# A change to a kernel

A Trainium2 kernel in raw Bass. Each change is traced through the code before it is run; then its result is given, and at the end why.

## The inputs

From the reference program:

~~~python
D_MODEL = 1024
BATCH = 1
SEQ = 256
DEPTH = 2
N_MIXERS = 2
HEAD_DIM = 64
N_HEADS = D_MODEL // HEAD_DIM
N_KV = 4
GQA = N_HEADS // N_KV
ROT_DIM = HEAD_DIM // 4
ROPE_THETA = 500000.0
NORM_EPS = 1e-6
Q_W = N_HEADS * HEAD_DIM
KV_W = N_KV * HEAD_DIM
CMP_LEN = 32
CMP_STRIDE = 16
CMP_HID = 4 * HEAD_DIM
SEL_BLOCK = 64
SEL_COUNT = 8
WINDOW = 256
NSA_Q_BLOCK = 32
NSA_IN = 2 * Q_W + 6 * KV_W + 3 * N_HEADS
MOBA_BLOCK = 256
MOBA_TOPK = 3
MOBA_Q_BLOCK = 8
MOBA_IN = 2 * Q_W + 2 * KV_W
N_A = (DEPTH + 1) // 2
N_B = DEPTH // 2
DEPTH_2 = 1
FFN_HIDDEN = 2816
FFN_RESIDUAL_WEIGHT = 0.5
MLA_HEADS = 8
MLA_NOPE_DIM = 64
MLA_ROPE_DIM = 32
MLA_V_DIM = 64
Q_LORA_RANK = 192
KV_LORA_RANK = 128
ROPE_THETA_2 = 10000.0
MAX_POS_OFFSET = 1024
FOX_HEADS = 8
FOX_HEAD_DIM = 64
FOX_WIDTH = FOX_HEADS * FOX_HEAD_DIM
FOX_BF_MIN = 1.0
FOX_BF_MAX = 6.0
MLA_WIDTH = MLA_HEADS * MLA_V_DIM
Q_BLOCK = 128
RMS_EPS = 1e-6
IN_WIDTH = sum(IN_SPLIT_SIZES)
_drawn_inputs = setup_inputs
def setup_inputs(seed=0):
    out = dict(first_inputs(seed))
    for name, value in second_inputs(seed + 1).items():
        if name != "x":
            out[name + "_2"] = value
    return out
def setup_inputs(seed=0):
    import zlib
    import numpy as np
    out = dict(_drawn_inputs(seed))
    spreads = {}
    factors = {'norm_g': 8.0,
     'ada_b': 5.153,
     'nsa_q_norm': 8.0,
     'nsa_k_norm': 8.0,
     'nsa_cmp_pe': 7.2,
     'nsa_cmp_b1': 8.0,
     'nsa_gate_b': 8.0,
     'moba_q_norm': 8.0,
     'moba_k_norm': 8.0,
     'ffn1_norm_2': 6.582,
     'mix_norm_2': 8.0,
     'mla_q_lat_norm_2': 8.0,
     'mla_kv_lat_norm_2': 22.754,
     'mla_q_nope_gain_2': 22.884,
     'mla_q_rope_gain_2': 27.446,
     'mla_k_nope_gain_2': 21.895,
     'mla_k_rope_gain_2': 32.736,
     'fox_q_gain_2': 8.0,
     'fox_k_gain_2': 8.0,
     'b_gate_2': 64.0,
     'ffn2_norm_2': 25.868}
    for name, (base, spread) in spreads.items():
        noise = np.random.default_rng([zlib.crc32(name.encode()), seed]).standard_normal(out[name].shape)
        drawn = base * np.exp(spread * noise) if base else spread * noise
        out[name] = __import__('jax').numpy.asarray(drawn.astype(out[name].dtype))
    for name, factor in factors.items():
        out[name] = (out[name] * factor).astype(out[name].dtype)
    return out
~~~

## The kernel

This version passes the check below. Parts that the changes do not touch are left out, as marked.

~~~python
import numpy as np
import concourse.bass as bass
from concourse import mybir
from concourse.alu_op_type import AluOpType as ALU
from contextlib import ExitStack
F32, F32R, I32 = mybir.dt.float32, mybir.dt.float32r, mybir.dt.int32
ACT = mybir.ActivationFunctionType
AX = mybir.AxisListType
P = 128
D = 1024
S = 256
TT = S // P
KT = D // P
HD = 64
NH, NKV = 16, 4
# ... lines 16 to 20 left out
CPAD = 32
# ... lines 22 to 27 left out
EPS = 1e-6
NEG, FLOOR = -1e30, -1e29
UNIT = 1024
Z_FIRST = 5
NRAW, NSPLIT = 7, 4
# ... lines 33 to 45 left out
    ada = lambda i, n0, n1: units_of([(f"ada{i}_{n}", KT, 512, False) for n in range(n0, n1)])
# ... lines 47 to 53 left out
    nsa = (in_turn(one("nsa_z0") + one("nsa_z1"), a[:8]) + a[8:14] + out[0:1] + a[14:18] + out[1:2] + a[18:22]
           + out[2:3] + a[22:] + out[4:6] + out[3:4] + out[6:])
# ... lines 56 to 67 left out
    units, at = [], 0
# ... lines 69 to 73 left out
    at, out = 0, {}
# ... lines 75 to 84 left out
ROT = 16
# ... lines 86 to 116 left out
    def at(self, key=0):
        return self.sem, self.values[key] if self.counted else 0
# ... lines 119 to 123 left out
    def wait_ge(self, sem, value):
        if self.met.get(sem.name, 0) < value:
            self.eng.wait_ge(sem, value)
            self.met[sem.name] = value
class Rehearsal:
    def then_inc(self, sem, by):
        return self
    def wait_ge(self, sem, value):
        return self
# ... lines 133 to 137 left out
def program(nc, wts, cols_d, rows_d, const_d, pos_d, gate_bias_d, x_d, out_d):
    units, _ = unit_list()
    of, size = {}, {}
    for u, (name, _, _, n, _, kt, _) in enumerate(units):
        of.setdefault(name, []).append(u)
        size[name] = (kt, n)
    split = [u for u in range(len(units)) if units[u][4]]
    place = {u: i for i, u in enumerate(split)}
    ctx = ExitStack()
    with ctx:
        def sb(name, shape, dt=F32, on=ctx):
            return on.enter_context(nc.sbuf_tensor(name, shape, dt))
# ... lines 150 to 154 left out
        w_hi = [sb(f"w_hi{i}", [P, UNIT], F32R) for i in range(NSPLIT)]
        w_lo = [sb(f"w_lo{i}", [P, UNIT], F32R) for i in range(NSPLIT)]
        x = sb("x", [P, TT, D])
        h_hi, h_lo = (sb(n, [P, KT, S], F32R) for n in ("h_hi", "h_lo"))
        scr = sb("scr", [P, TT, D])
        cols, rows, const = sb("cols", [P, NCOLS]), sb("rows", [P, NROWS]), sb("const", [P, NCONST])
        pos = sb("pos", [P, NANG], I32)
        ada = sb("ada", [P, 2, 3 * KT])
        cond = sb("cond", [P, KT])
        stats = sb("stats", [P, 1012])
        tmp = [sb(f"tmp{i}", [P, 512]) for i in range(2)]
        banks = [ctx.enter_context(nc.psum_tensor(f"bank{i}", [P, 512], F32)) for i in range(8)]
        pairs = [(banks[0], banks[1]), (banks[2], banks[3]), (banks[4], banks[5])]
# ... lines 168 to 189 left out
        minus_half = stat(2 * NH)
        fox_q_gain = stat(1)
        rs_head = stat(TT)
        halves, norm_ms, norm_rs = ([stat(n) for _ in range(5)] for n in (2 * TT, TT, TT))
# ... lines 194 to 202 left out
        gate_row = sb("gate_row", [P, D], on=mix)
# ... lines 204 to 213 left out
        o_hi, o_lo = (qs[:, :, :].rearrange("p (k i) s -> p i k s", i=2)[:, i, :, :] for i in range(2))
        mix.close()
        ffn1 = ExitStack()
        ffn_a = {1: [sb(f"a1_{n}", [P, FT, S], F32R, on=ffn1) for n in ("hi", "lo")]}
# ... lines 218 to 235 left out
        ffn_a[2] = [sb(f"a2_{n}", [P, FT, S], F32R, on=ffn2) for n in ("hi", "lo")]
# ... lines 237 to 242 left out
        const_in, cols_in, pos_in, rows_in, x_in, bias0_in, bias1_in, out_stored = (
            signal(n, 16) for n in ("const_in", "cols_in", "pos_in", "rows_in", "x_in", "gate_bias0_in",
                                    "gate_bias1_in", "out_stored"))
        rounded, rested, streamed = (signal(n) for n in ("w_rounded", "w_rested", "w_streamed"))
# ... lines 247 to 251 left out
        ada_scaled, ada_summed, ada_mac, ada_turned, ada_cols, ada_done, gate_row_done = (
            signal(n) for n in ("ada_scaled", "ada_summed", "ada_mac", "ada_turned", "ada_cols", "ada_done",
                                "gate_row_done"))
        x_scaled = signal("x_scaled")
        squared, norm_mean, norm_power, diag_done, x_turned, modulated, h_rounded, h_rested = (
            signal(n) for n in ("squared", "norm_mean", "norm_power", "diag_done", "x_turned", "modulated",
                                "h_rounded", "h_rested"))
        hn_copied, hn_squared, hn_summed, hn_power, hn_scaled, hn_roped, heads_turned, heads_placed, mix_placed = (
            signal(n) for n in ("hn_copied", "hn_squared", "hn_summed", "hn_power", "hn_scaled", "hn_roped",
                                "heads_turned", "heads_placed", "mix_placed"))
# ... lines 262 to 267 left out
        c_turned, pc_done, kc_rounded = signal("c_turned"), signal("pc_done"), signal("kc_rounded")
        gate_biased, gate_tanh, gates_turned, gates_done, z_tanh, z_done, v_done = (
            signal(n) for n in ("gate_biased", "gate_tanh", "gates_turned", "gates_done", "z_tanh", "z_done",
                                "v_done"))
        m_scored, m_reduced = signal("m_scored"), signal("m_reduced")
        scored, masked, shifted, exped, divided, p_turned, p_copied, valued = (
            signal(n) for n in ("scored", "masked", "shifted", "exped", "divided", "p_turned", "p_copied", "valued"))
        o_gated, o_rounded, o_rested, o_evicted, o_summed, o_turned, heads_rounded = (
            signal(n) for n in ("o_gated", "o_rounded", "o_rested", "o_evicted", "o_summed", "o_turned",
                                "heads_rounded"))
        y_gated, x_added, silu_done, act_done, act_turned, a_rounded, a_rested = (
            signal(n) for n in ("y_gated", "x_added", "silu_done", "act_done", "act_turned", "a_rounded", "a_rested"))
# ... lines 280 to 308 left out
        NB = NKV * NCMP
# ... lines 310 to 345 left out
        def head_items(w, scale, v0, kt0):
            return [dict(q=lambda t, h=h: q2_t[0:w, h, t * P:(t + 1) * P], k=lambda n, h=h: k2_t[0:w, h, 0:n],
                         v=lambda j, h=h: tokv2[:, j, v0 + h * HD:v0 + (h + 1) * HD], scale=scale,
                         out=o_acc[(h % 2) * HD:(h % 2 + 1) * HD, :], gate=None, first=True, last=True, cmp=None,
                         close=kt0 + h // 2 if h % 2 else None, st=[stat(TT) for _ in range(4)])
                    for h in range(8)]
        mix_items = head_items(FK, 1.0, 512, 4) + head_items(MQ, MQ ** -0.5, 0, 0)
        parts = ((0, QL), (QL, KVL), (QL + KVL, MR))
# ... lines 354 to 359 stand in the diff
            w = Lane(e)
            def linear(name, pair, lhs, ready, tokens_out, free, k0=0):
                hi, lo = lhs
                kts, n = size[name]
                pb, k = pairs[pair], 0
                for j, u in enumerate(of[name]):
                    m, wh, wl = units[u][2], w_hi[place[u] % NSPLIT], w_lo[place[u] % NSPLIT]
                    w.wait_ge(*rounded.at(u))
                    w.wait_ge(*rested.at(u))
                    for kk in range(m):
                        for at in ready(k0 + k + kk):
                            w.wait_ge(*at)
                    if j == 0:
                        for at in free:
                            w.wait_ge(*at)
                    for t in range(TT if tokens_out else 0):
                        for kk in range(m):
                            xs = [z[:, k0 + k + kk, t * P:(t + 1) * P] for z in (hi, lo)]
                            ws = [z[:, kk * n:(kk + 1) * n] for z in (wh, wl)]
                            for i, (q, p) in enumerate(((0, 0), (0, 1), (1, 0))):
                                mm = e.matmul(pb[t][:, 0:n], xs[q], ws[p], start=(k + kk == 0 and i == 0),
                                              stop=(k + kk == kts - 1 and i == 2))
                        mm.then_inc(*streamed((u, t)))
                    for kk in range(0 if tokens_out else m):
                        for b in range(n // P):
                            o = pb[b // 2][:, (b % 2) * S:(b % 2) * S + S]
                            xs = [z[:, k0 + k + kk, :] for z in (hi, lo)]
                            ws = [z[:, kk * n + b * P:kk * n + (b + 1) * P] for z in (wh, wl)]
                            for i, (p, q) in enumerate(((0, 0), (0, 1), (1, 0))):
                                mm = e.matmul(o, ws[p], xs[q], start=(k + kk == 0 and i == 0 and b % 2 == 0),
                                              stop=(k + kk == kts - 1 and i == 2 and (b % 2 == 1 or b == n // P - 1)),
                                              skip_group_check=True)
                    if not tokens_out:
                        mm.then_inc(*streamed((u, 1)))
                    k += m
                    yield j
            def whole(steps):
                for _ in steps:
                    pass
            def turn(bank, pieces):
                w.wait_ge(*const_in.at())
                for o, src in pieces:
                    mm = e.transpose(bank[0:int(np.prod(src.shape[1:])), o:o + src.shape[0]], src, ident)
                return mm
            def ada_columns(c, bank, free):
                acc, n = ada_acc[(c // 2 if c < 4 else c) % 2], c % 6
                w.wait_ge(*const_in.at())
                w.wait_ge(*(ada_mac if c < 4 else ada_summed).at((c, KT - 1)))
                w.wait_ge(*free)
                if n < 4:
                    for j in range(4):
                        mm = e.matmul(bank[:, j:j + 1], acc[:, j * P:(j + 1) * P], ones[:, 0:1], start=True, stop=True)
                else:
                    mm = e.matmul(bank[:, :], ones, acc[:, :], start=True, stop=True)
                mm.then_inc(*ada_turned(c))
            def norm_turns(i, free):
                for kp in range(KT // 2):
                    b = turned_x(i, kp)
                    for t in range(TT):
                        w.wait_ge(*x_scaled.at((i, kp // 2, t)))
                    w.wait_ge(*(free[kp] if kp < 3 or i == 0 else modulated.at((i, 0))))
                    turn(b, [(kk * S + t * P, scr[:, t, (2 * kp + kk) * P:(2 * kp + kk + 1) * P])
                             for kk in range(2) for t in range(TT)]).then_inc(*x_turned((i, kp)))
            def plain_turns(i, kps, stage, free):
                for kp in kps:
                    b = banks[4 + kp % 3]
                    for tt in range(TT):
                        w.wait_ge(*x_added.at((stage, kp // 2, tt)))
                    w.wait_ge(*(free[kp] if kp < 3 else h_rested.at((i, 1))))
# ... lines 429 to 435 stand in the diff
                w.wait_ge(*free)
                c0 = int(name[-1]) * 512 + p2 * 2 * P
                turn(bank, [((pp * TT + tt) * P, tokq[:, tt, c0 + pp * P:c0 + (pp + 1) * P])
                            for pp in range(2) for tt in range(TT)]).then_inc(*heads_turned((name, p2)))
            def k_turns(name, br, bank, free):
                w.wait_ge(*hn_roped.at((name, 1, len(hn[name]["parts"]) - 1)))
                w.wait_ge(*hn_scaled.at((name, 1, len(hn[name]["parts"]) - 1)))
                w.wait_ge(*free)
                turn(bank, [((g2 * TT + tt) * P, tokk[:, tt, br * S + g2 * P:br * S + (g2 + 1) * P])
                            for g2 in range(2) for tt in range(TT)]).then_inc(*heads_turned((name, br)))
            def compress_up(i, bank, free):
                k = 0
                for u in of[f"cmp_w1_{i}"]:
# ... lines 449 to 453 left out
                    for kk in range(m):
                        for j in range(2):
                            mm = e.matmul(bank[:, j * P:j * P + NB], r[:, kk * 256 + j * P:kk * 256 + (j + 1) * P],
                                          flat[i][:, k + kk, :], start=(k + kk == 0 and j == 0),
                                          stop=(k + kk == CJ - 1 and j == 1), skip_group_check=True)
                    mm.then_inc(*cmp_used(u))
                    k += m
                    yield k
            def compress_down(i, bank, free):
# ... lines 463 to 465 left out
                for j in range(2):
                    mm = e.matmul(bank[:, 0:HD], hid[:, i, j, :, :].rearrange("p g n -> p (g n)"),
                                  w2[:, j * HD:(j + 1) * HD], start=(j == 0), stop=(j == 1))
                mm.then_inc(*cmp_down(i))
            def compressed_scores(tt, banks_, free):
                for at in (heads_placed.at(("nsa_q1", 1)), kc_placed.at(), *free):
                    w.wait_ge(*at)
                for h in range(NH):
                    g, c0 = 2 * (h // 8) + h % 2, h % 8 * 2 * CPAD
                    mm = e.matmul(banks_[h // 8][:, c0:c0 + 2 * CPAD].rearrange("p (a n) -> p a n", a=2),
                                  qs[:, h, tt * P:(tt + 1) * P], kc_hl[:, :, g * CPAD:(g + 1) * CPAD], start=True,
                                  stop=True)
                mm.then_inc(*c_scored(tt))
            def compressed_turns(tt, bank, free):
                w.wait_ge(*c_exped.at((tt, 1)))
                w.wait_ge(*free)
                turn(bank, [(r * P, scr[:, tt, 512 + r * P:512 + (r + 1) * P])
                                for r in range(4)]).then_inc(*c_turned(tt))
# ... lines 484 to 629 left out
            for k in compress_up(1, banks[2], gelu_done.at((0, 1))):
                if k == 8:
                    w.wait_ge(*kc_doubled.at())
                    w.wait_ge(*kc_normed.at())
                    turn(banks[5], [(0, kc2[:, :, :].rearrange("p a d -> p (a d)"))]).then_inc(*kc_turned())
# ... lines 635 to 666 left out
            o_two = lambda s: lambda k: [o_rounded.at((s, k // 2)), o_rested.at((s, k // 2))]
            outs = [linear("nsa_out0", 1, (o_hi, o_lo), o_two("nsa"), True, [z_done.at(("nsa_z1", 1))]),
                    linear("nsa_out1", 2, (o_hi, o_lo), o_two("nsa"), True, [exped.at(("nsa", 7, 1, 1))])]
            def nsa_hook(i):
                if i == 0:
                    compressed_turns(1, banks[0], gate_row_done.at(4))
                if i == 1:
                    ada_columns(5, banks[0], pc_done.at(1))
                if i in (4, 6, 8):
                    next(outs[0])
                if i in (4, 6, 8, 10):
                    ada_columns(4 + i // 2, banks[0], o_gated.at(("nsa", i // 2 - 2)))
                if i in (9, 10):
                    next(outs[1])
# ... lines 681 to 709 stand in the diff
            outs2 = [linear("moba_out0", 1, (o_hi, o_lo), o_two("moba"), True, [z_done.at(("moba_z1", 1))]),
                     linear("moba_out1", 0, (o_hi, o_lo), o_two("moba"), True,
                            [o_gated.at(("moba", 3)), o_evicted.at(("moba", 3))])]
            def moba_hook(i):
                if i == 1:
                    ada_columns(10, banks[0], z_done.at(("moba_z0", 1)))
                if i in (3, 4, 5):
                    next(outs2[0])
# ... lines 718 to 729 left out
            def feed_forward(f, i, p0, stage, free, up_free):
                a_hi, a_lo = ffn_a[f]
                def act_turns(n):
# ... lines 733 to 735 left out
                    w.wait_ge(*(a_rested.at((f, n - 3)) if n > 2 else h_rested.at((i, (3, 5, 7)[n]))))
# ... lines 737 to 850 left out
        def scalar(e):
            w = Lane(e)
            ahead = [0]
            def rounds(u, more=NSPLIT - 1):
                while ahead[0] <= min(u + more, len(units) - 1):
                    v = ahead[0]
                    ahead[0] += 1
                    if v in place:
                        i, c = place[v], units[v][2] * units[v][3]
                        w.wait_ge(*fetched[v % NRAW].at(v))
                        if i >= NSPLIT:
                            w.wait_ge(*streamed.at((split[i - NSPLIT], 1)))
                        e.activation(w_hi[i % NSPLIT][:, 0:c], raw[v % NRAW][:, 0:c],
                                     ACT.Copy).then_inc(*rounded(v))
            def copy(out, src, **more):
                return e.activation(out, src, ACT.Copy, **more)
            def square_half(i, t, j, *after):
                for at in after:
                    w.wait_ge(*at)
                w.wait_ge(*squared.now())
                e.activation(squares[:, t, :], x[:, t, j * 512:(j + 1) * 512], ACT.Square, scale=D ** -0.5,
                             accum_out=halves[i][:, j * TT + t:j * TT + t + 1]).then_inc(*squared((i, t, j)))
            def norm_scales(i, *after):
                w.wait_ge(*norm_power.at(i))
                for at in after:
                    w.wait_ge(*at)
                for j in range(2):
                    for t in range(TT):
                        half = slice(j * 512, (j + 1) * 512)
                        copy(scr[:, t, half], x[:, t, half], scale=norm_rs[i][:, t:t + 1]).then_inc(*x_scaled((i, j, t)))
            def norm_rounds(i, kps=range(KT // 2), scale=None):
                for kp in kps:
                    k = 2 * kp
                    if i < 2:
                        v = tmp[kp % 2][:, :].rearrange("p (k t) -> p k t", k=2)
                        w.wait_ge(*modulated.at((i, kp)))
                        copy(h_hi[:, k:k + 2, :], v).then_inc(*h_rounded((i, k), (i, k + 1)))
                    else:
                        for kk in range(2):
                            w.wait_ge(*cols_in.at())
                            w.wait_ge(*x_turned.at((i, kp)))
                            copy(h_hi[:, k + kk, :], turned_x(i, kp)[:, kk * S:(kk + 1) * S],
                                 scale=scale[:, k + kk:k + kk + 1]).then_inc(*h_rounded((i, k + kk)))
            def head_squares(name, *after):
# ... lines 895 to 898 left out
                for tt in range(TT):
                    w.wait_ge(*streamed.at((of[name][-1], tt)))
                    if name.startswith("fox"):
                        w.wait_ge(*rs_headed.at())
                    e.activation(by_head(squares[:, tt, 0:c], d), by_head(h["pair"][tt][:, 0:c], d), ACT.Square,
                                 scale=rs_head[:, tt:tt + 1] if name.startswith("fox") else
                                 d ** -0.5).then_inc(*hn_squared((name, tt)))
            def head_copies(name, dst, *after):
# ... lines 907 to 910 left out
                for tt in range(TT):
                    w.wait_ge(*streamed.at((of[name][-1], tt)))
                    copy(dst(tt), by_head(h["pair"][tt][:, 0:c], d)).then_inc(*hn_copied((name, tt)))
                for tt in range(TT):
                    w.wait_ge(*hn_copied.at((name, tt)))
                    e.activation(by_head(squares[:, tt, 0:c], d), dst(tt), ACT.Square,
                                 scale=d ** -0.5).then_inc(*hn_squared((name, tt)))
            def q_places(name, gain, p2, bank):
# ... lines 919 to 921 left out
                for i, here in enumerate(HALVES):
                    copy(qs[here, h:h + 4, :].rearrange("p (k i) s -> p i k s", i=2)[:, i, :, :],
                         bank[here, :].rearrange("p (k s) -> p k s", k=2),
                         scale=col(gain)[here, :]).then_inc(*heads_rounded((name, p2, i)))
            def k_places(name, gain, br, bank):
                w.wait_ge(*heads_turned.at((name, br)))
                for i, here in enumerate(HALVES):
                    for there in HALVES:
                        copy(kh[there, :, br, :].rearrange("p (k i) s -> p i k s", i=2)[:, i, :, :],
                             bank[here, :].rearrange("p (k s) -> p k s", k=2),
                             scale=col(gain)[here, :]).then_inc(*heads_rounded((name, br, i)))
            def scale_chunk(c, j):
# ... lines 934 to 936 left out
                for kk in range(units[u][2]):
# ... lines 938 to 941 left out
                    copy(ada_acc[c % 2][:, :] if k == 0 else src, src,
                         scale=cond[:, k:k + 1]).then_inc(*ada_scaled((c, k)))
            def z_half(name, pair, i):
                v = tmp[i]
                w.wait_ge(*streamed.at((of[name][-1], 1)))
                if i == 0:
                    w.wait_ge(*dve_free_tmp(name))
# ... lines 949 to 955 stand in the diff
                    for x in range(2 if i < n else 0):
                        if i:
                            w.wait_ge(*valued.at((s, i - 1, x)))
                        w.wait_ge(*scored.at((s, i, x, 0)))
                        e.activation(soft_t[x][:, 0:2 * S], banks[4 + x][:, :], ACT.Exp,
                                     scale=HD ** -0.5).then_inc(*exped((s, i, x, 0)))
                        w.wait_ge(*scored.at((s, i, x, 1)))
                        e.activation(soft_t[x][:, 2 * S:3 * S], banks[6][:, x * S:(x + 1) * S], ACT.Exp,
                                     scale=HD ** -0.5).then_inc(*exped((s, i, x, 1)))
                    hook(i, 0)
                    pr = slots[s][i - 2]["close"] if 0 <= i - 2 < n else None
                    if pr is not None:
                        w.wait_ge(*o_gated.at((s, pr)))
                        copy(o_hi[:, 2 * pr:2 * pr + 2, :], gated[:, :, :]).then_inc(*o_rounded((s, pr)))
                    hook(i, 1)
            def attention(s, items, sm, pt, hook):
                n = len(items)
                for i in range(n + 6):
                    hook(i, 0)
                    if 0 <= i - 6 < n and items[i - 6]["close"] is not None:
                        pr = items[i - 6]["close"]
                        w.wait_ge(*valued.at((s, i - 6)))
                        copy(o2_hi[:, pr, :], o_acc).then_inc(*o_rounded((s, pr)))
                    if 0 <= i - 4 < n:
# ... lines 980 to 983 left out
                        copy(pt[j % 2][:, :], banks[6][:, 0:3 * P]).then_inc(*p_copied((s, j)))
                    hook(i, 1)
                    if 0 <= i - 1 < n:
                        j = i - 1
                        m, it = sm[j % 4], items[j]
                        _, ng, su, _ = it["st"]
                        w.wait_ge(*shifted.at((s, j)))
                        for t, (c0, c1) in enumerate(((0, P), (P, 3 * P))):
                            e.activation(m[:, c0:c1], m[:, c0:c1], ACT.Exp, bias=ng[:, t:t + 1], scale=it["scale"],
                                         accum_out=su[:, t:t + 1]).then_inc(*exped((s, j, t)))
                    hook(i, 2)
            def residual(s, names, i, squares_free=None, gain=None):
                for j, name in enumerate(names):
                    for step, u in enumerate(of[name]):
                        rounds(u)
                        if gain is not None and j == 1 and step == 1:
                            norm_rounds(i, (0, 1), gain)
                    for tt in range(TT if squares_free else 0):
                        square_half(i, tt, j, squares_free, x_added.at((s, j, tt)))
# ... lines 1003 to 1068 left out
            for j, u in enumerate(of["nsa_vsvw"]):
                rounds(u)
                if j == 1:
                    w.wait_ge(*cmp_down.at(1))
                    w.wait_ge(*zeroed.at(2))
                    for g in range(NKV):
                        gs = slice(g * CPAD, (g + 1) * CPAD)
                        copy(vc[gs, g, :], banks[6][gs, 0:HD]).then_inc(*vc_done(g))
# ... lines 1077 to 1080 left out
            for tt in range(TT):
                w.wait_ge(*streamed.at((of["nsa_vsvw"][-1], tt)))
                copy(tokv[:, tt, :, 0:HD], by_head(pairs[1][tt][:, :], HD)).then_inc(*v_done(("nsa", tt)))
# ... lines 1084 to 1090 left out
            def compressed_weights(tt):
                w.wait_ge(*c_shifted.at(tt))
                dst = scr[:, tt, 512:1024].rearrange("p (r g a n) -> p g r a n", r=4, g=2, a=2)
                for gp in range(2):
                    e.activation(dst[:, gp, :, :, :],
                                 scr[:, tt, gp * S:(gp + 1) * S].rearrange("p (r a n) -> p r a n", r=4, a=2),
                                 ACT.Exp, scale=HD ** -0.5).then_inc(*c_exped((tt, gp)))
            def compressed_copy(tt, bank):
                w.wait_ge(*c_turned.at(tt))
# ... lines 1100 to 1112 left out
            def nsa_hook(i, step):
                if step == 0 and i == 0:
                    compressed_copy(1, banks[0])
                    z_half("nsa_z1", 1, 0)
                    z_half("nsa_z1", 1, 1)
                if step == 1 and i < 8:
                    for k in (2 * i, 2 * i + 1):
                        scale_chunk(6 + k // 4, k % 4)
                if step == 1 and i in (2, 4, 6):
                    rounds(of["nsa_out0"][i // 2 - 1], 0)
# ... lines 1123 to 1131 stand in the diff
            for u in of["moba_q1"]:
                rounds(u)
            head_squares("moba_q1", hn_summed.at(("moba_q0", 1)))
            for u in of["moba_kv"]:
                rounds(u)
            for tt in range(TT):
                w.wait_ge(*streamed.at((of["moba_kv"][-1], tt)))
                copy(tokv[:, tt, 0:NKV, 0:HD], by_head(pairs[1][tt][:, S:2 * S], HD)).then_inc(*v_done(("moba", tt)))
            head_squares("moba_kv", hn_summed.at(("moba_q1", 1)))
# ... lines 1141 to 1169 left out
            def feed_forward(f, i, p0):
                a_hi, _ = ffn_a[f]
# ... lines 1172 to 1296 left out
        def vector(e):
            w = Lane(e)
            ahead = [0]
            def rests(u, more=NSPLIT - 2):
                while ahead[0] <= min(u + more, len(units) - 1):
                    v = ahead[0]
                    ahead[0] += 1
                    if v in place:
                        i, c = place[v], units[v][2] * units[v][3]
                        w.wait_ge(*rounded.at(v))
                        e.tensor_tensor(w_lo[i % NSPLIT][:, 0:c], raw[v % NRAW][:, 0:c],
                                        w_hi[i % NSPLIT][:, 0:c].bitcast(F32), ALU.subtract).then_inc(*rested(v))
# ... lines 1309 to 1312 left out
            def norm_means(i):
                for t in range(TT):
                    for j in range(2):
                        w.wait_ge(*squared.at((i, t, j)))
                e.scalar_tensor_tensor(norm_ms[i], halves[i][:, 0:TT], EPS, halves[i][:, TT:2 * TT], ALU.add,
                                       ALU.add).then_inc(*norm_mean(i))
# ... lines 1319 to 1325 left out
            def norm_modulates(i, kps=range(KT // 2)):
                sc, sh = ada[:, i, KT:2 * KT], ada[:, i, 0:KT]
                def rest(kp):
                    w.wait_ge(*h_rounded.at((i, 2 * kp)))
                    e.tensor_tensor(h_lo[:, 2 * kp:2 * kp + 2, :], tmp[kp % 2][:, :].rearrange("p (k t) -> p k t", k=2),
                                    h_hi[:, 2 * kp:2 * kp + 2, :].bitcast(F32),
                                    ALU.subtract).then_inc(*h_rested((i, 2 * kp), (i, 2 * kp + 1)))
                for kp in kps:
                    w.wait_ge(*ada_done.at((i, kp // 2)))
                    w.wait_ge(*x_turned.at((i, kp)))
                    if kp > 1:
                        w.wait_ge(*h_rested.at((i, 2 * kp - 3)))
                    for kk in range(2):
                        k = 2 * kp + kk
                        mod = e.tensor_scalar(tmp[kp % 2][:, kk * S:(kk + 1) * S],
                                              turned_x(i, kp)[:, kk * S:(kk + 1) * S], sc[:, k:k + 1],
                                              sh[:, k:k + 1], ALU.mult, ALU.add)
                    mod.then_inc(*modulated((i, kp)))
                    if kp != kps[0]:
                        rest(kp - 1)
                rest(kps[-1])
# ... lines 1347 to 1414 left out
            def residual(s, names, p0, scale, *after, norm=None):
                for at in after:
                    w.wait_ge(*at)
                for j, name in enumerate(names):
                    for step_, u in enumerate(of[name]):
                        rests(u)
                        if norm and j == 1 and step_ == 1:
                            norm_rests(*norm, range(KT // 2))
                    for tt in range(TT):
                        o, b = x[:, tt, j * 512:(j + 1) * 512], pairs[p0[j]][tt]
                        w.wait_ge(*streamed.at((of[name][-1], tt)))
                        if scale is None:
                            if j:
                                w.wait_ge(*x_added.at((s, 0, tt)))
                            e.tensor_tensor(tmp[tt][:, :], b[:, :], gate_row[:, j * 512:(j + 1) * 512],
                                            ALU.mult).then_inc(*y_gated((s, j, tt)))
                            w.wait_ge(*y_gated.at((s, j, tt)))
                            e.tensor_tensor(o, o, tmp[tt][:, :], ALU.add).then_inc(*x_added((s, j, tt)))
                        else:
                            e.scalar_tensor_tensor(o, b[:, :], scale, o, ALU.mult,
                                                   ALU.add).then_inc(*x_added((s, j, tt)))
# ... lines 1436 to 1517 left out
                        e.tensor_scalar(ng, mx, -it["scale"], None, ALU.mult).then_inc(*shifted((s, j)))
# ... lines 1519 to 1671 left out
            def compressed_shift(tt):
# ... lines 1673 to 1693 left out
                e.tensor_tensor(sv, sv, bcast(c_mx[tt].unsqueeze(2), [P, NH, CPAD]),
                                ALU.subtract).then_inc(*c_shifted(tt))
# ... lines 1696 to 1728 left out
            def nsa_hook(i, step_):
# ... lines 1730 to 1732 left out
                if step_ == 0 and i == 1:
                    z_products("nsa_z1", 1, 1, 0)
                    z_products("nsa_z1", 1, 1, 1)
                if step_ == 1 and i == 2:
                    ada_column(5, banks[0])
                if step_ == 1 and i in (4, 6, 8, 10):
                    ada_column(4 + i // 2, banks[0])
                if step_ == 1 and i in (3, 5, 7):
                    rests(of["nsa_out0"][i // 2 - 1], 0)
# ... lines 1742 to 1751 stand in the diff
                rests(u)
                if j == 0:
                    head_sums("moba_q0")
                if j == 3:
                    head_scales("moba_q0")
            for j, u in enumerate(of["moba_kv"]):
                rests(u)
                if j == 0:
                    head_sums("moba_q1")
# ... lines 1761 to 1793 left out
            residual("moba", ["moba_out0", "moba_out1"], (1, 0), None, gate_row_done.at(11), z_done.at(("moba_z1", 1)),
                     norm=(2, col("ffn1")))
            def feed_forward(f, i, p0):
                a_hi, a_lo = ffn_a[f]
                def act_rests(n):
                    b = banks[4 + (n + 1) % 3]
                    w.wait_ge(*a_rounded.at((f, n)))
                    e.scalar_tensor_tensor(a_lo[:, 2 * n:2 * n + 2, :], b[:, :].rearrange("p (k t) -> p k t", k=2), 1.0,
                                           a_hi[:, 2 * n:2 * n + 2, :].bitcast(F32), ALU.mult,
                                           ALU.subtract).then_inc(*a_rested((f, n)))
# ... lines 1804 to 1951 left out
        def gpsimd(e):
# ... lines 1953 to 1957 left out
            def rope(v, cs, sn, n, dim, done, key, *after):
# ... lines 1959 to 1969 left out
                e.tensor_tensor(v, a1, a2, ALU.add).then_inc(*done(key))
                w.wait_ge(*done.at(key))
            def power(out, ms, done, *after):
# ... lines 1973 to 1977 left out
                e.tensor_tensor(out, ms, minus_half[:, 0:ms.shape[1]], ALU.pow).then_inc(*done)
            def norm(i):
                w.wait_ge(*norm_mean.at(i))
                w.wait_ge(*filled.at())
                e.tensor_tensor(norm_rs[i], norm_ms[i], minus_half[:, 0:TT], ALU.pow).then_inc(*norm_power(i))
# ... lines 1983 to 1989 left out
            def sum_chunk(c, j):
                u = of[f"ada{c // 6}_{c % 6}"][j]
                acc = ada_acc[c % 2][:, :]
                for kk in range(units[u][2]):
# ... lines 1994 to 1997 left out
                    if k:
                        e.tensor_tensor(acc, acc, raw[u % NRAW][:, kk * 512:(kk + 1) * 512],
                                        ALU.add).then_inc(*ada_summed((c, k)))
            e.memset(minus_half, -0.5).then_inc(*filled())
# ... lines 2002 to 2009 left out
            power(kc_rs, kc_ms, kc_power(), kc_squared.at())
            head_ropes("nsa_q0", 0)
            rope(kc2[:, 0:1, 0:16], table(cs1, TT), table(sn1, TT), 1, 16, hn_roped, "kc", kc_normed.at())
            e.tensor_copy(kc2[:, 1, :], kc2[:, 0, :]).then_inc(*kc_doubled())
            head_power("nsa_q1")
            head_ropes("nsa_q0", 1)
            head_ropes("nsa_q1")
# ... lines 2017 to 2023 stand in the diff
            head_ropes("moba_q0", 1)
            head_power("moba_kv")
            head_ropes("moba_q1")
            head_ropes("moba_kv")
            for c in range(10, 12):
                for j in range(4):
                    sum_chunk(c, j)
            norm(2)
            w.wait_ge(*streamed.at((of["ffn1_down1"][-1], 1)))
# ... lines 2033 to 2042 left out
            def fox_tails(name, src, one, sums):
                for tt in range(TT):
                    v, cu = heads(src, tt, FK), decay[:, 2, tt, :].unsqueeze(2)
                    w.wait_ge(*sums_done.at())
                    w.wait_ge(*streamed.at((of["ffn1_down1"][-1], 1)))
# ... lines 2048 to 2068 left out
        def sync(e):
            w = Lane(e)
            def fetch(u):
                _, _, m, n, _, _, at = units[u]
# ... lines 2073 to 2107 left out
        for engine in (tensor, scalar, vector, gpsimd, sync):
# ... lines 2109 to 2120 left out
    pairs = head_order()
# ... lines 2122 to 2129 left out
    halves = lambda name, m: out.update({f"{name}{j}": m[:, j * 512:(j + 1) * 512] for j in range(2)})
# ... lines 2131 to 2165 left out
    units, total = unit_list()
    mats = chunk_arrays(a)
    out = np.empty((P, total), np.float32)
    for name, k, m, n, _, _, at in units:
# ... lines 2170 to 2193 left out
    pair = lambda gain: column(ones(ROT), gain[ROT:], ones(ROT), gain[ROT:])
# ... lines 2195 to 2215 left out
    at = np.arange(NKV)[:, None] * CPAD + np.arange(NCMP)[None, :]
# ... lines 2217 to 2233 left out
~~~

## The check

Each version is built for the chip and then run in the instruction-level simulator with its race detector on. The run must end, and the outputs must be finite and agree with the reference within bounds. A version can fail by a data race, a semaphore race, a deadlock, NaN or inf, wrong values, a read of memory that it has not written, or a refusal by the build. The simulator fills memory that was never written with NaN and refuses most reads of bytes that still belong to an earlier tile.

## Change 1, to the kernel above

~~~diff
--- before.py
+++ after.py
@@ -354,6 +354,8 @@
         lat_ms, lat_rs = stat(TT * 3), stat(TT * 3)
         lat_v = (tmp[0], tmp[1], tmp[0])
         lat_cols = ((0, P, col("q_lat")[:, 0:1]), (P, QL - P, col("q_lat")[:, 1:2]), (QL, KVL, col("kv_lat")))
+        def turned_tile(t, kp):
+            return banks[((6, 7), (4, 5))[t][kp // 2]], kp % 2 * S
         def turned_x(i, kp):
             return banks[4 + (kp if i == 0 else kp % 3)]
         def tensor(e):
@@ -429,7 +431,7 @@
                     turn(b, [(kk * S + t * P, x[:, t, (2 * kp + kk) * P:(2 * kp + kk + 1) * P])
                              for kk in range(2) for t in range(TT)]).then_inc(*x_turned((i, kp)))
             def h_of(i):
-                return lambda k: [h_rounded.at((i, k)), h_rested.at((i, k))]
+                return lambda k: [z.at((i, k, 1) if i == 1 else (i, k)) for z in (h_rounded, h_rested)]
             def q_turns(name, p2, bank, free):
                 w.wait_ge(*hn_roped.at((name, 1, 0)))
                 w.wait_ge(*hn_scaled.at((name, 1, 0)))
@@ -681,29 +683,57 @@
             pair_attention("nsa", [v_done.at(("nsa", 1)), pc_done.at(1), zeroed.at(3)],
                            [[m_reduced.at(("nsa", 23)), c_masked.at(1)], [m_reduced.at(("nsa", 23)), pc_done.at(0)],
                             lambda pr: ada_cols.at(5 + pr) if pr else gate_row_done.at(5)], nsa_hook)
-            next(outs[0])
-            next(outs[1])
-            next(outs[1])
+            def tile_products(name, j, t, pair, lhs, ready, *free):
+                (hi, lo), (kts, n), u = lhs, size[name], of[name][j]
+                m, k, wh, wl = units[u][2], units[u][1], w_hi[place[u] % NSPLIT], w_lo[place[u] % NSPLIT]
+                w.wait_ge(*rounded.at(u))
+                w.wait_ge(*rested.at(u))
+                for at in free:
+                    w.wait_ge(*at)
+                for kk in range(m):
+                    for at in ready(k + kk, t):
+                        w.wait_ge(*at)
+                    xs = [z[:, k + kk, t * P:(t + 1) * P] for z in (hi, lo)]
+                    ws = [z[:, kk * n:(kk + 1) * n] for z in (wh, wl)]
+                    for i, (q, p) in enumerate(((0, 0), (0, 1), (1, 0))):
+                        mm = e.matmul(pairs[pair][t][:, 0:n], xs[q], ws[p], start=(k + kk == 0 and i == 0),
+                                      stop=(k + kk == kts - 1 and i == 2))
+                mm.then_inc(*streamed((u, t)))
+            def tile_turns(t, free):
+                for kp in range(KT // 2):
+                    w.wait_ge(*x_scaled.at((1, kp // 2, t)))
+                    w.wait_ge(*free[kp // 2])
+                    turn(turned_tile(t, kp)[0], [(turned_tile(t, kp)[1] + kk * P,
+                                                  scr[:, t, (2 * kp + kk) * P:(2 * kp + kk + 1) * P])
+                                                 for kk in range(2)]).then_inc(*x_turned((1, t, kp)))
+            for t in range(TT):
+                for half, j in ((0, 3), (1, 2), (1, 3)):
+                    tile_products(f"nsa_out{half}", j, t, 1 + half, (o_hi, o_lo), lambda k, _: o_two("nsa")(k))
             def residual(s, names, first_pair, lhs, ready, free, i=None, turned=()):
                 for j, name in enumerate(names):
                     for step in linear(name, (first_pair + j) % 2, lhs, ready, True, free[j]):
                         if i and j == 1 and step == 1:
                             plain_turns(i, (0, 1), s, turned)
-            norm_turns(1, [y_gated.at(("nsa", 1, 0)), y_gated.at(("nsa", 1, 1)), exped.at(("nsa", 7, 1, 1))])
-            whole(linear("moba_q0", 1, (h_hi, h_lo), h_of(1), True, [y_gated.at(("nsa", 0, 1))]))
+            tile_turns(0, [exped.at(("nsa", 7, 1, 1)), o_evicted.at(("nsa", 7))])
+            h_tile = lambda k, t: [h_rounded.at((1, k, t)), h_rested.at((1, k, t))]
+            for t in range(TT):
+                for j in range(4):
+                    if t == 0 and j == 3:
+                        tile_turns(1, [y_gated.at(("nsa", 1, 0)), y_gated.at(("nsa", 1, 1))])
+                    tile_products("moba_q0", j, t, 1, (h_hi, h_lo), h_tile, y_gated.at(("nsa", 0, 1)))
             whole(linear("moba_q1", 0, (h_hi, h_lo), h_of(1), True, [o_gated.at(("nsa", 3)), ada_cols.at(9)]))
             whole(linear("moba_kv", 1, (h_hi, h_lo), h_of(1), True, [hn_scaled.at(("moba_q0", 1, 0))]))
             for j in linear("moba_z0", 0, (h_hi, h_lo), h_of(1), False, [hn_scaled.at(("moba_q1", 1, 0))]):
                 if j == 1:
-                    q_turns("moba_q0", 0, banks[5], modulated.at((1, 1)))
-                    q_turns("moba_q0", 1, banks[6], modulated.at((1, 2)))
+                    q_turns("moba_q0", 0, banks[5], modulated.at((1, 1, 3)))
+                    q_turns("moba_q0", 1, banks[6], modulated.at((1, 1, 3)))
             first = {0: heads_placed.at(("moba_q0", 1)), 1: heads_placed.at(("moba_kv", 0)),
                      2: heads_placed.at(("moba_q1", 0)), 3: heads_placed.at(("moba_q1", 1))}
             for j in linear("moba_z1", 1, (h_hi, h_lo), h_of(1), False,
                             [hn_scaled.at(("moba_kv", 1, 0)), v_done.at(("moba", 1))]):
                 if j == 0:
-                    k_turns("moba_kv", 0, banks[7], ada_cols.at(9))
-                    q_turns("moba_q1", 0, banks[4], modulated.at((1, 3)))
+                    k_turns("moba_kv", 0, banks[7], modulated.at((1, 1, 3)))
+                    q_turns("moba_q1", 0, banks[4], modulated.at((1, 1, 3)))
                     q_turns("moba_q1", 1, banks[5], heads_placed.at(("moba_q0", 0)))
                 for n in range(max(4 * j - 4, 0), 4 * j):
                     maxima_scores("moba", n, filling_free("moba", n, first))
@@ -949,7 +979,7 @@
                 e.activation(v[:, :], pairs[pair][i][:, :], ACT.Tanh, scale=0.5).then_inc(*z_tanh((name, i)))
             def dve_free_tmp(name):
                 return {"nsa_z0": h_rested.at((0, KT - 1)), "nsa_z1": z_done.at(("nsa_z0", 1)),
-                        "moba_z0": h_rested.at((1, KT - 1)), "moba_z1": z_done.at(("moba_z0", 1))}[name]
+                        "moba_z0": h_rested.at((1, KT - 1, 1)), "moba_z1": z_done.at(("moba_z0", 1))}[name]
             def pair_attention(s, hook):
                 n = len(slots[s])
                 for i in range(n + 3):
@@ -1123,9 +1153,38 @@
                 if step == 1 and i == 7:
                     rounds(of["nsa_out0"][3], 0)
             pair_attention("nsa", nsa_hook)
-            residual("nsa", ["nsa_out0", "nsa_out1"], 1, hn_summed.at(("nsa_q1", 1)))
-            norm_scales(1, c_turned.at(1))
-            norm_rounds(1)
+            def tile_scales(t):
+                w.wait_ge(*norm_power.at((1, t)))
+                w.wait_ge(*c_turned.at(1))
+                for j in range(2):
+                    half = slice(j * 512, (j + 1) * 512)
+                    copy(scr[:, t, half], x[:, t, half], scale=norm_rs[1][:, t:t + 1]).then_inc(*x_scaled((1, j, t)))
+            def tile_round(t, kp):
+                k, here = 2 * kp, slice(t * P, (t + 1) * P)
+                w.wait_ge(*modulated.at((1, t, kp)))
+                copy(h_hi[:, k:k + 2, here], tmp[t][:, kp % 2 * S:(kp % 2 + 1) * S].rearrange(
+                    "p (k t) -> p k t", k=2)).then_inc(*h_rounded((1, k, t), (1, k + 1, t)))
+            q0, free_squares = of["moba_q0"], hn_summed.at(("nsa_q1", 1))
+            rounds(of["nsa_out1"][3], 0)
+            rounds(q0[0], 0)
+            square_half(1, 0, 0, free_squares, x_added.at(("nsa", 0, 0)))
+            square_half(1, 0, 1, x_added.at(("nsa", 1, 0)))
+            rounds(q0[1], 0)
+            tile_scales(0)
+            tile_round(0, 0)
+            square_half(1, 1, 0, x_added.at(("nsa", 0, 1)))
+            rounds(q0[2], 0)
+            tile_round(0, 1)
+            square_half(1, 1, 1, x_added.at(("nsa", 1, 1)))
+            rounds(q0[3], 0)
+            tile_round(0, 2)
+            tile_scales(1)
+            tile_round(0, 3)
+            tile_round(1, 0)
+            tile_round(1, 1)
+            rounds(of["moba_q1"][0], 0)
+            tile_round(1, 2)
+            tile_round(1, 3)
             for u in of["moba_q0"]:
                 rounds(u)
             head_squares("moba_q0", squared.at((1, 1, 1)))
@@ -1742,10 +1801,72 @@
                 if step_ == 1 and i == 8:
                     rests(of["nsa_out1"][1], 0)
             pair_attention("nsa", nsa_hook)
-            residual("nsa", ["nsa_out0", "nsa_out1"], (1, 2), None, gate_row_done.at(5), z_done.at(("nsa_z1", 1)),
-                     x_in.at())
-            norm_means(1)
-            norm_modulates(1)
+            for at in (gate_row_done.at(5), z_done.at(("nsa_z1", 1)), x_in.at()):
+                w.wait_ge(*at)
+            def half_gated(j, tt):
+                w.wait_ge(*streamed.at((of[f"nsa_out{j}"][-1], tt)))
+                if j:
+                    w.wait_ge(*x_added.at(("nsa", 0, tt)))
+                e.tensor_tensor(tmp[tt][:, :], pairs[1 + j][tt][:, :], gate_row[:, j * 512:(j + 1) * 512],
+                                ALU.mult).then_inc(*y_gated(("nsa", j, tt)))
+            def half_added(j, tt):
+                o = x[:, tt, j * 512:(j + 1) * 512]
+                w.wait_ge(*y_gated.at(("nsa", j, tt)))
+                e.tensor_tensor(o, o, tmp[tt][:, :], ALU.add).then_inc(*x_added(("nsa", j, tt)))
+            def tile_mean(t):
+                for j in range(2):
+                    w.wait_ge(*squared.at((1, t, j)))
+                e.scalar_tensor_tensor(norm_ms[1][:, t:t + 1], halves[1][:, t:t + 1], EPS,
+                                       halves[1][:, TT + t:TT + t + 1], ALU.add, ALU.add).then_inc(*norm_mean((1, t)))
+            def tile_modulate(t, kp):
+                bank, at = turned_tile(t, kp)
+                w.wait_ge(*ada_done.at((1, kp // 2)))
+                w.wait_ge(*x_turned.at((1, t, kp | 1)))
+                if kp > 1:
+                    w.wait_ge(*h_rested.at((1, 2 * kp - 3, t)))
+                for kk in range(2):
+                    k, o = 2 * kp + kk, kp % 2 * S + kk * P
+                    mod = e.tensor_scalar(tmp[t][:, o:o + P], bank[:, at + kk * P:at + (kk + 1) * P],
+                                          ada[:, 1, KT + k:KT + k + 1], ada[:, 1, k:k + 1], ALU.mult, ALU.add)
+                mod.then_inc(*modulated((1, t, kp)))
+            def tile_rest(t, kp):
+                k, here = 2 * kp, slice(t * P, (t + 1) * P)
+                w.wait_ge(*h_rounded.at((1, k, t)))
+                e.tensor_tensor(h_lo[:, k:k + 2, here], tmp[t][:, kp % 2 * S:(kp % 2 + 1) * S].rearrange(
+                    "p (k t) -> p k t", k=2), h_hi[:, k:k + 2, here].bitcast(F32),
+                                ALU.subtract).then_inc(*h_rested((1, k, t), (1, k + 1, t)))
+            q0 = of["moba_q0"]
+            rests(q0[0], 0)
+            half_gated(0, 0)
+            half_added(0, 0)
+            half_gated(1, 0)
+            half_added(1, 0)
+            half_gated(0, 1)
+            tile_mean(0)
+            half_added(0, 1)
+            rests(q0[1], 0)
+            tile_modulate(0, 0)
+            half_gated(1, 1)
+            tile_rest(0, 0)
+            half_added(1, 1)
+            tile_modulate(0, 1)
+            rests(q0[2], 0)
+            tile_rest(0, 1)
+            tile_modulate(0, 2)
+            tile_mean(1)
+            rests(q0[3], 0)
+            tile_rest(0, 2)
+            tile_modulate(0, 3)
+            tile_rest(0, 3)
+            tile_modulate(1, 0)
+            tile_modulate(1, 1)
+            tile_rest(1, 0)
+            tile_rest(1, 1)
+            tile_modulate(1, 2)
+            rests(of["moba_q1"][0], 0)
+            tile_rest(1, 2)
+            tile_modulate(1, 3)
+            tile_rest(1, 3)
             for u in of["moba_q0"]:
                 rests(u)
             for j, u in enumerate(of["moba_q1"]):
@@ -2017,7 +2138,10 @@
             for c in range(4, 10):
                 for j in range(4):
                     sum_chunk(c, j)
-            norm(1)
+            for t in range(TT):
+                w.wait_ge(*norm_mean.at((1, t)))
+                e.tensor_tensor(norm_rs[1][:, t:t + 1], norm_ms[1][:, t:t + 1], minus_half[:, 0:1],
+                                ALU.pow).then_inc(*norm_power((1, t)))
             head_power("moba_q0")
             head_ropes("moba_q0", 0)
             head_power("moba_q1")
~~~

### Trace

1. Hunks in order.
   - `turned_tile(t, kp)` maps tile 0 to banks 6 and 7, and tile 1 to banks 4 and 5, two `kp` per bank at column 0 or 256.
   - `h_of(1)` takes keys `(1, k, 1)`.
   - Tensor: the tails of `nsa_out0`/`nsa_out1`, the turns and `moba_q0` go token tile by token tile, with new bank waits on banks 4 to 7.
   - `dve_free_tmp("moba_z0")` becomes `h_rested (1, 7, 1)`.
   - Scalar: squares, scales and rounds are per tile, mixed with weight rounds.
   - Vector: residual, mean, modulate and rest are per tile, in `tmp[t]`.
   - Gpsimd: two `[P, 1]` pows replace `norm(1)`.

2. Are any weight units missed or doubled? The hooks call `next(outs[0])` at i = 4, 6, 8 and `next(outs[1])` at 9, 10. That leaves out0 unit 3 and out1 units 2 and 3, matching `((0, 3), (1, 2), (1, 3))`. `k = units[u][1]` is the start row tile, as in `for name, k, m, n, _, _, at in units`. With n = 512, m = 2, unit 3 covers k = 6, 7 and the stop falls on kts - 1 = 7. `start` is false for these units, so bits in banks 2 to 5 stay set and the sums accumulate. `moba_q0` unit 0 gives `start` at k = 0 for each tile, in its own bank 2 or 3. The groups are whole.

3. Is a split slot overwritten while tile 1 still needs it? `rounds` waits for `streamed.at((split[i - NSPLIT], 1))`, and tile 0 is issued before tile 1 for every unit; the PE completes matmuls in program order. The printed slices `out[4:6] + out[3:4] + out[6:]` give the order out1_0, out1_1, out0_3, out1_2, out1_3, then presumably q0. So q0_0 waits on out1_1, q0_1 on out0_3, q0_2 on out1_2, q0_3 on out1_3, and q1_0 on (q0_0, 1). `w_lo` inherits this through `rounded`. Slots hold.

4. Deadlock is the main question for such interleaving, so the queues are walked together.
   - Scalar rounds q0_0 after hook work only; vector `rests(q0[0], 0)` then passes.
   - Vector gates and adds tile 0; PE has streamed (out0_3, 0) and (out1_3, 0). Scalar squares (1,0,0) and (1,0,1), then rounds q0_1, which needs (out0_3, 1); PE gets there without further help.
   - Vector `tile_mean(0)` needs those two squares only. Gpsimd pows column 0, scalar `tile_scales(0)`, PE `tile_turns(0)`.
   - Vector adds (0, 1), rests q0_1, then `tile_modulate(0, 0)` waits for turn `kp | 1` = 1. Scalar rounds it; vector gates (1, 1), rests it and adds (1, 1).

5. Middle trip. Vector `rests(q0[2], 0)` needs the scalar to pass `square_half(1, 1, 0)`, whose `x_added (nsa, 0, 1)` is already issued. `tile_mean(1)` needs `square_half(1, 1, 1)`, which needs `x_added (nsa, 1, 1)`, issued before. Before that square, the scalar's `tile_round(0, 1)` needs `tile_modulate(0, 1)`, also earlier. `rests(q0[3], 0)` follows with (out1_3, 1) streamed. Vector `tile_rest(0, 3)` needs scalar `tile_scales(1)` to pass, fed by mean 1. No loop there.

6. Last trip. `tile_modulate(1, 0)` needs `tile_turns(1)`, behind q0 units 0 to 2 on tile 0. Unit 2 reads k = 4, 5, rested by `tile_rest(0, 2)`, issued earlier. Vector `rests(of["moba_q1"][0], 0)` waits for a round that needs (q0_0, 1). PE reaches it after q0_3 on tile 0 (`tile_rest(0, 3)`, done) and k = 0, 1 on tile 1 (`tile_rest(1, 0)`, done). The scalar reaches that round after `tile_round(1, 1)`. The remaining two rounds follow. The queues drain.

7. Is `tmp[t]` overwritten early? `half_gated(1, t)` waits `x_added (nsa, 0, t)`. `tile_modulate(t, 0)` waits on a turn that descends from scale, power, mean, square and `x_added (nsa, 1, t)`. For kp = 2 the wait is `h_rested (1, 1, t)`, the rest of kp 0, which used the same half; for kp = 3 it is `(1, 3, t)`, the rest of kp 1. Each rest follows its `h_rounded`, so the scalar read is finished too.

8. Do PE and a reader meet in a bank? The Trainium skill's PSUM page makes any two engines on one bank and quadrant a collision, so each bank is followed.
   - Banks 2 and 3: `moba_q0` waits `y_gated (nsa, 0, 1)`, later in vector order than (nsa, 0, 0).
   - Banks 4 and 5: tile 1 turns wait `y_gated (nsa, 1, 0)` and `(nsa, 1, 1)` respectively.
   - Bank 6: tile 0 turns wait `exped (nsa, 7, 1, 1)`, the last printed reader. Modulation waits for the odd turn, so both writes to the bank are over.
   - Bank 7: the wait is `o_evicted.at(("nsa", 7))`. The signalling line is left out; the key could be per slot (0 to 7) or per close, and `o_evicted.at(("moba", 3))` does not settle which. This stays open.

9. Later tenants of banks 4 to 7: both `moba_q0` q_turns, the k_turns on bank 7 and the first `moba_q1` q_turns all wait `modulated (1, 1, 3)`, the final modulation. The second `moba_q1` turn in bank 5 keeps `heads_placed`, behind it. All are closed.

10. Are aggregated keys high enough? `h_of(1)` uses tile 1 only. On scalar and on vector, every tile 0 round or rest precedes its tile 1 counterpart for the same k, so the count covers both. `moba_z0` takes `tmp` after `(1, 7, 1)`, the last rest of all.

11. Scratch and statistics. `tile_scales(0)` writes `scr[:, 0]` after `c_turned.at(1)`, while vector may still add into `x[:, 1]`: disjoint. `tile_mean` reads columns t and TT + t, exactly those that `accum_out` at `j * TT + t` fills. The gpsimd pow operands are SBUF `[P, 1]` columns; `minus_half` was filled at its queue's start and the earlier powers used it. The definition of `squares` is left out; squares of tile 1 now follow scaling of tile 0, but they touch index t = 1.

12. Could a hidden line still name an old key, such as `x_turned (1, 3)` or `h_rested (1, 7)`? Printed uses with two-part keys concern i = 0 or the later norms; `norm_turns` and `norm_modulates` no longer run for i = 1. The unprinted lines cannot be decided.

13. Weighing: no printed line yields a race, cycle or wrong index. The riskiest new access is the turn of tile 0 into bank 7, ordered by `o_evicted.at(("nsa", 7))`; next is the reuse of `tmp[t]`, closed by `h_rested.at((1, 2 * kp - 3, t))`. The forecast is a pass, with the remaining doubt on the bank 7 signal and unseen keys.

Verdict before the run: it passes the check (chance of passing: 82 in 100).

### Result

The version passed the check. It also gave the right result on a Trainium2 chip.

## Why change 1 passed

A near version failed with a data race:

~~~text
PsumBankConflict: PSUM bank conflict (core 0): DVE READ(bank6) and the earlier PE WRITE(bank6) both use PSUM bank 6, partitions 0-31, and nothing orders them: the earlier instruction is PE instruction #1149 and engine DVE is only synchronized with PE instructions through #1147.
Prior Instruction I-1412 :  PE Matmult out=[dt.float32@bank6_set+384:[[512, 128], [1, 128]]] in=[dt.float32@const_set:[[827, 128], [1, 128]], dt.float32@scr_set+384:[[2048, 128], [1, 128]]] start_tensor_calc=True stop_tensor_calc=True is_transpose=True tile_size=(128, 128) tile_position=(0, 0)  update:S[x_turned]++1
[cut]
~~~

From that version to this one:

~~~diff
--- before.py
+++ after.py
@@ -1822,5 +1822,5 @@
                 bank, at = turned_tile(t, kp)
                 w.wait_ge(*ada_done.at((1, kp // 2)))
-                w.wait_ge(*x_turned.at((1, t, kp)))
+                w.wait_ge(*x_turned.at((1, t, kp | 1)))
                 if kp > 1:
                     w.wait_ge(*h_rested.at((1, 2 * kp - 3, t)))
~~~

The easiest place to break is the sharing of one PSUM bank by two turns. `turned_tile` returns `banks[((6, 7), (4, 5))[t][kp // 2]], kp % 2 * S`. For tile 0, turns 0 and 1 therefore both write bank 6, at columns 0 to 255 and 256 to 511. Each turn increments `x_turned` on its own. Waiting only for turn 0 would let the Vector read run beside the PE writes of turn 1. Disjoint columns do not help: the Trainium skill's PSUM page says two engines in one bank and quadrant collide.

The line that keeps it right is `w.wait_ge(*x_turned.at((1, t, kp | 1)))`: the modulation of an even `kp` waits for the odd turn too.

The near version waited for `kp`. Its message names a DVE read of bank 6 against PE instruction #1149, writing at offset 384 from `scr_set+384`. That is tile 0, kp 1, kk 1: 2 · 1 + 1 = 3, and 3 · 128 = 384. DVE was synchronized only through #1147. With two transposes per turn, #1149 is the second of turn 1 and #1147 likely the last of turn 0. The reader is likely `tile_modulate(0, 0)`. Before the change, `norm_modulates` waited once per `kp`, and `turned_x` gave neighbouring turns different banks.

The trace in hindsight. Step 8 decided it: "Modulation waits for the odd turn, so both writes to the bank are over." That is the condition whose absence the near run reports. Step 13 ranked bank 7's first write and `tmp[t]` as riskiest instead, though the near failure sat on the wait that step 8 had closed.

Step 4 says the scalar rounds q0_0 "after hook work only"; the printed code first calls `rounds(of["nsa_out1"][3], 0)`. This leaves its conclusion intact.

The bank 7 signal `o_evicted.at(("nsa", 7))` in step 8, the definition of `squares` in step 11 and the unseen keys in step 12 rested on left-out lines. The simulator pass shows no fault from them in that run, and the chip run gave right results; neither shows the hidden lines themselves.

To carry over. When a change packs several PE turns into one PSUM bank and signals each separately, check that every reader on another engine waits for the last write into that bank, not merely for the write of its own columns, unless the later write itself waits for that reader.
